# A change to a kernel

A Trainium2 kernel in raw Bass. Each change is traced through the code before it is run; then its result is given, and at the end why.

## The inputs

From the reference program:

~~~python
D_MODEL = 2048
BATCH = 1
SEQ = 256
DEPTH = 2
MIX_WIDTH = 2048
CONV_WIDTH = 1024
CONV_KERNEL = 31
MOBA_HEADS = 8
MOBA_HEAD_DIM = 128
MOBA_WIDTH = MOBA_HEADS * MOBA_HEAD_DIM
MOBA_BLOCK = 256
MOBA_TOPK = 3
MOBA_QCHUNK = 32
EVEN_IN = 3 * CONV_WIDTH + 4 * MOBA_WIDTH
DSA_HEADS = 16
DSA_HEAD_DIM = 128
DSA_WIDTH = DSA_HEADS * DSA_HEAD_DIM
Q_LORA = 512
KV_LORA = 256
IDX_HEADS = 16
IDX_DIM = 64
DSA_TOPK_MAX = 256
DSA_QCHUNK = 128
ODD_IN = Q_LORA + KV_LORA + IDX_DIM + IDX_HEADS + DSA_WIDTH
N_EVEN = (DEPTH + 1) // 2
N_ODD = DEPTH // 2
EPS = 1e-6
DEPTH_2 = 1
CHUNK = 64
GDN_HEAD_DIM = 128
GDN_WIDTH = D_MODEL // 2
GDN_HEADS = GDN_WIDTH // GDN_HEAD_DIM
SC_WIDTH = D_MODEL - GDN_WIDTH
GDN_CONV = 4
SC_CONV = 3
FFN_CONV = 3
N_MEM = 256
XATTN_HEADS = 4
XATTN_HEAD_DIM = D_MODEL // XATTN_HEADS
D_FF = ((8 * D_MODEL // 3 + 255) // 256) * 256
N_MIX_IN = 4 * GDN_WIDTH + 2 * GDN_HEADS + 3 * SC_WIDTH
_drawn_inputs = setup_inputs
def setup_inputs(seed=0):
    out = dict(first_inputs(seed))
    for name, value in second_inputs(seed + 1).items():
        if name != "x":
            out[name + "_2"] = value
    return out
def setup_inputs(seed=0):
    import zlib
    import numpy as np
    out = dict(_drawn_inputs(seed))
    spreads = {}
    factors = {'even_norm': 7.387,
     'even_b_glu': 8.0,
     'even_b_dw': 5.939,
     'even_conv_ln_g': 8.0,
     'even_conv_ln_b': 8.0,
     'even_b_pw': 6.928,
     'odd_norm': 4.069,
     'odd_q_norm': 5.566,
     'odd_kv_norm': 8.0,
     'odd_ik_ln_g': 5.506,
     'odd_ik_ln_b': 6.53,
     'mix_norm_2': 3.703,
     'gdn_out_norm_2': 34.821,
     'xattn_norm_2': 8.0,
     'mem_norm_2': 8.0,
     'ffn_norm_2': 21.149,
     'final_norm_2': 7.853}
    for name, (base, spread) in spreads.items():
        noise = np.random.default_rng([zlib.crc32(name.encode()), seed]).standard_normal(out[name].shape)
        drawn = base * np.exp(spread * noise) if base else spread * noise
        out[name] = jnp.asarray(drawn.astype(out[name].dtype))
    for name, factor in factors.items():
        out[name] = (out[name] * factor).astype(out[name].dtype)
    return out
~~~

## The kernel

This version passes the check below. Parts that the changes do not touch are left out, as marked.

~~~python
from contextlib import ExitStack, contextmanager
import numpy as np
import concourse.bass as bass
from concourse import mybir
F32 = mybir.dt.float32
F32R = mybir.dt.float32r
ACT = mybir.ActivationFunctionType
ALU = mybir.AluOpType
AX_X = mybir.AxisListType.X
P = 128
T = 256
TT = T // P
# ... lines 13 to 27 left out
GH = 8
# ... lines 29 to 36 left out
FFN_PARTS = [(0, 16), (16, 16), (32, 12)]
# ... lines 38 to 66 left out
    for p, (_, tiles) in enumerate(FFN_PARTS):
# ... lines 68 to 71 left out
        g.n0, g.s0, g.c0, g.d0, g.f0, g.w0 = n, st, c, paired, f, w
# ... lines 73 to 82 left out
class Chain:
    def __init__(self, eng, sem):
        self.eng, self.sem, self.n, self.reg = eng, sem, 0, None
    def count(self):
        return self.n if self.reg is None else self.n + self.reg
    def link(self, ins):
        self.n += 1
        ins.then_inc(self.sem, 1)
        self.eng.wait_ge(self.sem, self.count())
    @contextmanager
    def loop(self, first, end, step):
        n0 = self.n
# ... lines 95 to 100 left out
def param_rows(a):
# ... lines 102 to 116 left out
    for t, table in enumerate(tables):
        r = 0
        for name, src in table:
            cols[name] = t * P + r
            loads.append((t, r, name, src))
# ... lines 122 to 124 left out
    return loads, cols, len(tables)
class Steps:
    def __init__(self):
        self.count, self.place, self.order = {}, {}, []
# ... lines 129 to 135 stand in the diff
        def put(eng, *names):
# ... lines 137 to 144 stand in the diff
            ("cross", c), ("t_t", a), ("cross", d), ("t_t", b), ("v_turn", a, b), ("cross2", c), ("join", a),
# ... lines 146 to 160 stand in the diff
            ("join_c", b), ("join2_c", a, b), ("t_t_c", c), ("uw_c", a), ("t_t_c", d), ("uw_c", b), ("join_c", c),
            ("o_copy", a), ("join_c", d), ("o_copy", b), ("join2_c", c, d), ("o_square", (0,)), ("uw_c", c),
            ("o_root", (0,)), ("uw_c", d), ("o_copy", c, d), ("o_square", (1,)), ("o_root", (1,)))
    def add(self, eng, name, *key):
        self.count[eng] = self.count.get(eng, 0) + 1
        self.place[name, key] = (eng, self.count[eng])
        self.order.append((eng, name, key))
    def of(self, eng, first=0):
        return [(name, key) for e, name, key in self.order if e == eng][first:]
def build(nc, a, out):
    S = segments()
# ... lines 172 to 175 left out
    def place(name, shape, dt=F32, off=None):
        size = int(np.prod(shape[1:])) * (2 if dt == mybir.dt.bfloat16 else 4)
        if off is None:
            off, at[0] = at[0], (at[0] + size + 31) // 32 * 32
        assert base + off + size <= nc.sbuf_usable_end, (name, base + off + size - nc.sbuf_usable_end)
        return nc.alloc_sbuf_tensor_at(name, shape, dt, offset=base + off)
    KB = 1024
# ... lines 183 to 200 left out
    ident = place("ident", [P, P])
# ... lines 202 to 215 left out
    SCR = at[0]
    at[0] += 8 * KB + 256
    AR = at[0]
# ... lines 219 to 262 left out
    qkv = place("qkv", [P, 3 * GH, T], off=AR)
# ... lines 264 to 266 left out
    chp = place("chp", [P, PAD + T], off=SCR)
    mat = {}
    for i, (name, n) in enumerate((("triu", P), ("neg_u", P), ("strict_u", P), ("neg_bd", P), ("neg_c", CHUNK), ("eye_c", CHUNK))):
        mat[name] = place(name, [P, n], off=SCR + 2048 + i * 512)
    sm = {}
    for i, (name, k) in enumerate((("abt", TT * 16), ("beta", TT * GH), ("lg", TT * GH), ("at", TT * GH), ("sp", TT * GH),
                                   ("gcum", TT * GH), ("eg", TT * GH), ("dl", TT * GH), ("bg", TT * GH), ("alog", GH), ("dtb", GH))):
# ... lines 274 to 286 stand in the diff
                     "vb": halves["LL"], "kd": halves["PP"], "kbg": halves["PP"], "u": halves["RA"], "vn": halves["RA"],
                     "wT": halves["MM"], "P2s": halves["PP"], "P4s": halves["QQ"], "Ms": halves["QQ"]}
            if t:
                tiles["eg"] = tiles["qd"] = halves["eg"]
            for name, (pair_, k) in {"LT": ("LL", 0), "L": ("LL", 1), "P2": ("PP", 0), "P2T": ("PP", 1), "P4": ("QQ", 0),
                                     "P4T": ("QQ", 1), "M": ("QQ", 0), "MT": ("QQ", 1), "T0": ("QQ", 0), "XJ": ("QQ", 1),
                                     "R": ("RA", 0), "Aoff": ("RA", 1), "P8T": ("EE", 0), "DT": ("EE", 1), "WT": ("EE", 0),
# ... lines 294 to 299 stand in the diff
    o_std = place("o_std", [P, 2, GH], off=SCR + 7488)
    memin = place("memin", [P, TT, D], off=AR)
    xv = place("xv", [P, TT, D], off=AR)
    xv_hi = place("xv_hi", [P, TT, WIDE], F32R, off=STAGE)
    xv_lo = place("xv_lo", [P, TT, D], F32R, off=AR)
    xk = place("xk", [P, KT, T], off=AR + 16 * KB)
    xpt = place("xpt", [P, 2, TT, T], F32R, off=SCR + 4 * KB)
# ... lines 307 to 321 left out
    for _, tiles in FFN_PARTS:
# ... lines 323 to 331 left out
    ps = [nc.alloc_psum_tensor(f"ps{i}", [P, 512], F32) for i in range(8)]
    acc = ps[0:ACC]
    names = ["params_loaded", "tables_loaded", "tables_turned", "x_loaded00", "x_loaded01", "x_loaded10", "x_loaded11", "gain_loaded", "first_loaded", "second_loaded", "first_hi", "first_lo", "consts_ready", "rows_turned", "params_ready",
             "hi_ready", "lo_ready", "acc_ready", "drained", "summed", "gated", "posted",
             "row_ready", "emptied", "squared", "gained", "totalled", "std_ready", "rstd_ready", "scaled_dve", "scaled_act", "turned",
             "scaled_one", "based", "half_std", "half_rstd", "ht_hi", "ht_ready", "tiles_read", "agate_read", "hhi_ready", "h_ready", "x_normed", "gain1_loaded", "gain_out_loaded",
             "conv_tap", "bg_ready", "conv_total", "conv_mean", "conv_centred", "conv_sq", "conv_var", "conv_std", "conv_normed", "conv_silu",
             "scores_ready", "masked", "max_ready", "exp_done", "p_ready", "pt_turned", "pt_ready",
# ... lines 340 to 346 stand in the diff
    ukv_loaded = [nc.alloc_semaphore(f"ukv_loaded{i}") for i in range(UKV)]
    loaded = [nc.alloc_semaphore(f"ring_loaded{i}") for i in range(RING)]
    seg_of_chunk = {g.c0 + j: (g, j) for g in order for j in range(g.chunks)}
# ... lines 350 to 374 left out
    def emptied(g, units, add=0):
# ... lines 376 to 379 left out
        to, first = {"e_gt": (sig, 0), "e_gt1": (sig, 4), "e_bgate": (bg, 0), "e_agate": (ag, 0), "o_gate0": (gate, 0), "o_gate1": (gate, 8),
                     "g_z": (gz, 0)}[g.name]
# ... lines 382 to 418 left out
    def ffn_src(g, i, b):
        t0, _ = FFN_PARTS[int(g.name[-1])]
        return wview(a["w_ffn_up_2"][0], g)[:, :, bass.ds(i * 2 * P + b * D_FF + t0 * P, 2 * P)]
    steps = Steps()
    def after(eng, name, *key):
        e, n = steps.place[name, key]
        eng.wait_ge(sem["gdn_" + e], n)
# ... lines 426 to 440 left out
    def _(sp):
# ... lines 442 to 487 left out
    def _(pool):
        ch = Chain(pool, sem["pool_chain"])
# ... lines 490 to 492 left out
        ch.link(pool.affine_select(out=ident[:], in_=ident[:], compare_op=ALU.not_equal, fill=1.0, base=0,
                                   pattern=[[-1, P]], channel_multiplier=1))
# ... lines 495 to 513 left out
        pool.wait_ge(sem["acc_ready"], S["o_gate1"].n0 + 8)
# ... lines 515 to 517 left out
        pool.dma_start(gain1[:], a["final_norm"].unsqueeze(0).to_broadcast([P, D])).then_inc(sem["gain1_loaded"], 16)
        pool.wait_ge(sem["ht_ready"], KT * 3)
        def select(m, cols, pattern, base_, mult, fill=0.0, op=ALU.is_ge):
# ... lines 521 to 528 left out
        for name, base_, fill in (("triu", 0, 0.0), ("neg_u", 0, NEG), ("strict_u", -1, 0.0)):
# ... lines 530 to 532 left out
        for b in range(P // CHUNK):
            r = slice(b * CHUNK, (b + 1) * CHUNK)
            ch.link(pool.tensor_copy(mat["neg_c"][r], mat["neg_bd"][r, r]))
            ch.link(pool.tensor_copy(mat["eye_c"][r], ident[r, r]))
# ... lines 537 to 542 stand in the diff
            up = S[f"f_up{p}"]
            if p:
                down = S[f"f_down{p - 1}"]
                pool.wait_ge(sem["acc_ready"], down.n0 + down.units)
# ... lines 547 to 557 left out
        pool.wait_ge(sem["acc_ready"], last.n0 + last.units)
        pool.dma_start(gain_out[:], a["final_norm_2"].unsqueeze(0).to_broadcast([P, D])).then_inc(sem["gain_out_loaded"], 16)
# ... lines 560 to 565 left out
    def bank_x(t, hh):
        return ps[(2 + 2 * hh, 6 - 6 * hh)[t]]
    def bank_y(t, hh):
        return ps[(3 + 2 * hh, 7 - 6 * hh)[t]]
# ... lines 570 to 585 left out
    for norm_, g_ in BEHIND.items():
# ... lines 587 to 604 left out
    def _(pe):
        mm = nc.tensor.matmul
        def highs_first(g, n):
# ... lines 608 to 616 left out
            ins.then_inc(sem["acc_ready"], 1)
        def unit(g, j, n, i=None, rhs=None, tiles_ready=None, norm=None, read=None):
# ... lines 619 to 652 left out
            ins.then_inc(sem["acc_ready"], 1)
# ... lines 654 to 671 left out
        def wide_unit(g, j, cat, tiles_ready, act0, parts=range(TT), tile=None, piece=None):
# ... lines 673 to 697 left out
            if t == TT - 1 and piece in (None, 3):
                ins.then_inc(sem["acc_ready"], 1)
# ... lines 700 to 780 left out
        nc.tensor.transpose(ps[1][:, 0:GAIN], rows[0:GAIN, 0, :], ident[0:GAIN, 0:GAIN]).then_inc(sem["rows_turned"], 1)
        for _ in range(12):
# ... lines 783 to 954 left out
        tr = nc.tensor.transpose
        rows_ = [slice(b * CHUNK, (b + 1) * CHUNK) for b in range(P // CHUNK)]
        first, second = rows_
        def four(o, lhs, rhs):
            for i in range(4):
                ins = mm(o[:, i * P:(i + 1) * P], lhs(i), rhs(i), start=True, stop=True)
            return ins
# ... lines 962 to 977 left out
        def ab_turn():
# ... lines 979 to 982 left out
        def cumsum():
            pe.wait_ge(sem["masks_ready"], 1)
            after(pe, "log_decay")
            lg = sm["lg"]
            for t in range(TT):
                r = lg[:, t * GH:(t + 1) * GH]
                mm(ps[3][:, t * GH:(t + 1) * GH], mat["triu"][:], r, start=True, stop=True)
                ins = mm(ps[3][:, 16 + t * GH:16 + (t + 1) * GH], ones[:], r, start=True, stop=True)
            return ins
# ... lines 992 to 1010 stand in the diff
            after(pe, "a_t", t, hh)
            return chunks4(bank_x(t, hh), lambda i, r: gt[2 * t + hh]["AT"][r, i, r], eye)
        def pow2(t, hh):
            after(pe, "attn" if t else "low", t, hh)
            chunks4(bank_y(t, hh), small(t, hh, "LT"), small(t, hh, "L"), 0)
            return chunks4(bank_y(t, hh), small(t, hh, "L"), small(t, hh, "LT"), 1)
        def pow4(t, hh):
            after(pe, "pow2_c", t, hh)
# ... lines 1019 to 1022 left out
        def pow8(t, hh):
# ... lines 1024 to 1082 left out
        def o_state(t, hh):
# ... lines 1084 to 1087 left out
            for i in range(4):
                o = bank_y(t, hh)[:, i * P:(i + 1) * P]
                if t:
                    mm(o, gt[2 * t + hh]["qd"][:, i, :], state[:, 4 * hh + i, :], start=True, stop=False)
                ins = mm(o, gt[2 * t + hh]["attnT"][:, i, :], gt[2 * t + hh]["vn"][:, i, :], start=not t, stop=True)
            if t:
                return ins
            return four(bank_x(t, hh), tile(t, hh, "kd"), tile(t, hh, "vn"))
        def o_turn(t):
            after(pe, "o_scale", t)
# ... lines 1098 to 1104 stand in the diff
        def go(name, *key):
            code[name](*key).then_inc(sem["gdn_pe"], 1)
        def gdn_beside(s0):
            def also(j):
                s = s0 + j
                if s == 2:
# ... lines 1111 to 1126 stand in the diff
            go(name, *key)
        wide_seg("g_out", tiles_ready=H_GROUPS["gdn"], first=1, norm=4)
        pe.wait_ge(sem["ht_ready"], KT * norm_at[4] + 12)
        seg("x_k", norm=4)
# ... lines 1131 to 1202 left out
    def _(act):
        af = nc.scalar.activation
# ... lines 1205 to 1209 left out
        def split(g, j, n, i=None):
# ... lines 1211 to 1213 left out
            if i is not None or n >= WHL:
                act.wait_ge(sem["acc_ready"], kn - WHL + 1)
# ... lines 1216 to 1222 left out
        def drain(g, n, i=None):
# ... lines 1224 to 1226 left out
            act.wait_ge(sem["acc_ready"], kn + 1)
# ... lines 1228 to 1287 left out
        def drain_to(n1):
            for n in range(st["drained"], n1):
                drain(seg_of_unit[n][0], n)
            st["drained"] = max(st["drained"], n1)
        def late_silu(i):
            act.wait_ge(sem["posted"], S["g_qkv"].s0 + 4 * i + 4)
            v = qkv[:, bass.ds(4 * i, 4), :].rearrange("p a t -> p (a t)")
            af(v, v, ACT.Silu).then_inc(sem["qkv_silu"], 1)
        def seg(name, late=None, unrolled=False, tail=None):
            g = S[name]
            straight = g.units % 4 != 0 or g.name == "o_small" or unrolled or g.per_chunk > 2 or g.gated
            for j in range(g.units if straight else 4):
                split_to(g.n0 + j + 1)
                drain_to(g.n0 + j + 1 - LAG)
# ... lines 1302 to 1315 left out
        def section(name, ahead=WHL):
            drain_to(S[name].n0)
            split_to(min(S[name].n0 + ahead, UNITS))
        def group_done(g, c, t):
            if t == 0:
                act.wait_ge(sem["row_ready"], g.w0 + c + 1)
            else:
                act.wait_ge(sem["acc_ready"], g.n0 + 4 * c + 4)
# ... lines 1324 to 1328 left out
        def square(tile, which, t, c):
            if st["squared"] >= 2:
                act.wait_ge(sem["squared"], st["squared"] - 1)
            af(dump[:, st["squared"] % 2, :], tile, ACT.Square, scale=D ** -0.5, accum_out=part[:, which, t, c:c + 1]).then_inc(sem["squared"], 1)
# ... lines 1333 to 1341 left out
        def wide_seg(name, beside):
            g = S[name]
            for j in range(g.units):
                split_to(g.n0 + j + 1)
                drain_to(g.n0 + j + 1 - LAG)
# ... lines 1347 to 1350 left out
        def deviation(count, which=0):
            act.wait_ge(sem["totalled"], count)
            af(root[:, which, :], root[:, which, :], ACT.Sqrt, bias=eps[:]).then_inc(sem["std_ready"], 1)
# ... lines 1354 to 1362 left out
        def root_of(t, based, std, which=0):
            act.wait_ge(sem["squared"], st["squared"])
            act.wait_ge(sem["based"], based)
            af(root[:, 0, t:t + 1], part[:, which, t, 3:4], ACT.Sqrt, bias=so_far[:, which, t:t + 1]).then_inc(sem[std], 1)
        def halved_rows(k, roots, free, source):
            act.wait_ge(sem["rstd_ready"], roots)
            scaled(k, source, 1, 4)
            act.wait_ge(sem["acc_ready"], free.n0 + free.units)
            for p in range(8):
                hi(k, p)
        def halved_norm(k, roots, based, g, then):
            drain_to(S[then].n0)
# ... lines 1375 to 1386 left out
        def norm(k, source, roots, free):
# ... lines 1388 to 1390 left out
            for c in range(5):
                if c < 4:
                    scaled(k, row_of(source, c), c)
                if c >= 1:
# ... lines 1395 to 1398 left out
                    if c == 1 and free is not None:
                        act.wait_ge(sem["acc_ready"], free.n0 + free.units)
# ... lines 1401 to 1458 left out
        drain_to(agate.n0 + 6)
# ... lines 1460 to 1462 left out
        drain_to(agate.n0 + 7)
        functions_to("e_agate", 6)
        def conv_round(q):
            act.wait_ge(sem["agate_read"], q + 1)
            h_round(H_GROUPS["conv"] + q, 1, lambda _: conv[:, 4 * q:4 * q + 4],
                    lambda _: act.wait_ge(sem["conv_silu"], 4 * q + 4), 4 * q)
        def qe_round(q):
            if q == 0:
                act.wait_ge(sem["acc_ready"], agate.n0 + 8)
                act.wait_ge(sem["o_drained"], HEADS)
            h_round(H_GROUPS["qe"] + q, 1, lambda _: qe[:, 4 * q:4 * q + 4], lambda _: None, CT + 4 * q)
        def ya_round(q):
            if q == 0:
                act.wait_ge(sem["acc_ready"], pw.n0 + 8)
            h_round(H_GROUPS["ya"] + q, 1, lambda _: ya[:, 4 * q:4 * q + 4],
                    lambda _: act.wait_ge(sem["posted"], pw.s0 + 4 * q + 4), 4 * q)
# ... lines 1479 to 1485 left out
        for j in range(3):
            split_to(e_out.n0 + j + 1)
            drain_to(pw.n0 + 6 + j)
# ... lines 1489 to 1494 left out
        drain_to(S["o_gate0"].n0)
# ... lines 1496 to 1520 left out
        drain_to(S["o_gate1"].n0 - 2)
        split_to(S["o_gate1"].n0 + 1)
        drain_to(S["o_gate1"].n0)
        seg("o_gate1", index_beside)
        split_to(S["o_q"].n0 + 2)
        drain_to(S["o_q"].n0 - 2)
# ... lines 1527 to 1529 left out
        drain_to(S["o_q"].n0)
# ... lines 1531 to 1549 left out
        drain_to(S["o_out"].n0 - 2)
        ukt_copy(V_AHEAD)
        vk_copy(V_AHEAD - 1)
        drain_to(S["o_out"].n0)
# ... lines 1554 to 1583 left out
        drain_to(S["g_qkv"].n0)
# ... lines 1585 to 1605 left out
        flat4 = lambda t: t[:].rearrange("p a t -> p (a t)")
        def ab_exp():
            act.wait_ge(sem["gdn_loaded"], 32)
# ... lines 1609 to 1614 left out
        def cum_exp():
# ... lines 1616 to 1618 left out
        def to_last_exp():
            after(act, "to_last")
            return af(sm["dl"][:], sm["dl"][:], ACT.Exp)
        def l2_square(s):
            if s >= 1:
                after(act, "l2_scale", s - 1)
            else:
                act.wait_ge(sem["qkv_silu"], 6)
                after(act, "ab_turn")
            return af(l2[:], qkv[:, 2 * s:2 * s + 2, :], ACT.Square)
        def l2_root(s):
# ... lines 1630 to 1637 stand in the diff
        def copier(step, bank_, name):
            def go(t, hh):
                after(act, step, t, hh)
                return af(flat4(gt[2 * t + hh][name]), bank_(t, hh)[:], ACT.Copy)
            return go
        def small_copier(step, name):
            def go(t, hh):
                after(act, step, t, hh)
                return af(flat4(gt[2 * t + hh][name]), bank_x(t, hh)[:, 0:4 * CHUNK], ACT.Copy)
# ... lines 1647 to 1650 left out
        def t_t_c(t, hh):
            after(act, "t_t", t, hh)
            g_, o = gt[2 * t + hh], bank_x(t, hh)
# ... lines 1654 to 1675 left out
        def o_square(t):
# ... lines 1677 to 1679 left out
            for hh in range(2):
                ins = af(bank_x(t, hh)[:], flat(o_tok[:, 4 * hh:4 * hh + 4, :]), ACT.Square)
            return ins
        def o_root(t):
            after(act, "o_total", t)
            return af(o_std[:, t, :], o_std[:, t, :], ACT.Sqrt, bias=eps[:], scale=1.0 / P)
        code = dict(ab_exp=ab_exp, cum_exp=cum_exp, to_last_exp=to_last_exp, l2_square=l2_square, l2_root=l2_root,
                    decay_q=decay_q, decay=decay, pow2_c=copier("pow2", bank_y, "P2s"), pow4_c=copier("pow4", bank_x, "P4s"),
                    pow8_c=small_copier("pow8", "P8T"), d_turn_c=small_copier("d_turn", "DT"),
                    cross_c=copier("cross", bank_x, "Ms"), cross2_c=small_copier("cross2", "M2"), t_t_c=t_t_c, join_c=join_c,
                    join2_c=join2_c, uw_c=uw_c, o_copy=o_copy, o_square=o_square, o_root=o_root)
        def go(name, *key):
            code[name](*key).then_inc(sem["gdn_act"], 1)
        def gdn_beside(s0):
            def also(i, b):
# ... lines 1695 to 1697 left out
                if s in (6, 10, 11):
                    go({6: "ab_exp", 10: "cum_exp", 11: "to_last_exp"}[s])
                if 12 <= s <= 27:
                    go("l2_root" if s % 2 else "l2_square", (s - 12) // 2)
                if s == 31:
                    for hh in range(2):
                        go("decay", 0, hh)
            return also
# ... lines 1706 to 1715 stand in the diff
            if (name, key) == ("d_turn_c", (1, 1)):
                ysc_round(1)
            if (name, key) == ("join2_c", (0, 1)):
                roots_table()
            if (name, key) == ("uw_c", (1, 1)):
# ... lines 1721 to 1724 left out
        for q in range(2):
            after(act, "o_gate", 1)
            af(h_hi[:, 4 * q:4 * q + 4], qkv[:, 4 * q:4 * q + 4], ACT.Copy).then_inc(sem["hhi_ready"], 1)
# ... lines 1728 to 1749 left out
        for j in range(x_v.units):
            split_to(x_v.n0 + j + 1)
            drain_to(x_v.n0 + j + 1 - LAG)
# ... lines 1753 to 1794 left out
        for j in range(16):
# ... lines 1796 to 1798 left out
            drain_to(S["x_q"].n0 + j + 1 - LAG)
            heads_beside(j)
        def o_round(q):
            if q < 3:
                act.wait_ge(sem["tiles_read"], 3 + q + 1)
            else:
                act.wait_ge(sem["acc_ready"], S["x_q"].n0 + 16)
            act.wait_ge(sem["o_drained"], A_X + q + 1)
            af(h_hi[:, 4 * q:4 * q + 4], xk[:, 4 * q:4 * q + 4], ACT.Copy).then_inc(sem["hhi_ready"], 1)
        for q in range(3):
            split_to(S["x_out"].n0 + q + 1)
            query_round(12 + q)
            drain_to(S["x_q"].n0 + 14 + q)
# ... lines 1812 to 1823 left out
        for p in range(3):
# ... lines 1825 to 1836 left out
            for j in range(down.units):
                split_to(down.n0 + j + 1)
                drain_to(down.n0 + j + 1 - LAG)
# ... lines 1840 to 1858 left out
    def _(dve):
        ch = Chain(dve, sem["dve_chain"])
        tt, stt = nc.vector.tensor_tensor, nc.vector.scalar_tensor_tensor
# ... lines 1862 to 1864 left out
        def split(g, j, n, i=None):
# ... lines 1866 to 1868 left out
            if g.wide:
                size = g.kq * WIDE
                u0 = ((n - g.n0) % 2) * size
                tt(flat(wlo[slot])[:, 0:size], flat(ring[c % RING])[:, u0:u0 + size],
                   flat(whi[slot])[:, 0:size].bitcast(F32), ALU.subtract).then_inc(sem["lo_ready"], 1)
                return
            u0 = ((n - g.n0) % g.per_chunk) * P
            tt(wlo[slot][:, 0:g.kt, 0:m], chunk(c % RING, g)[:, :, u0:u0 + m],
               whi[slot][:, 0:g.kt, 0:m].bitcast(F32), ALU.subtract).then_inc(sem["lo_ready"], 1)
# ... lines 1878 to 1942 left out
        def seg(name, also=None, links=0, unrolled=False, sums_first=False):
# ... lines 1944 to 1963 left out
        def add(g, c):
            for t in range(TT):
                if t == 0:
                    dve.wait_ge(sem["row_ready"], g.w0 + c + 1)
                else:
                    dve.wait_ge(sem["acc_ready"], g.n0 + 4 * c + 4)
                v = x[:, t, c * WIDE:(c + 1) * WIDE]
                tt(v, v, pair(g, c)[t][:], ALU.add).then_inc(sem["emptied"], 1)
# ... lines 1972 to 1985 left out
        def total(squared, which=0):
            dve.wait_ge(sem["squared"], squared)
            return nc.vector.tensor_reduce(root[:, which, :], part[:, which], AX_X, ALU.add)
        def inverse(count, rstd, which=0):
            dve.wait_ge(sem["std_ready"], count)
            return nc.vector.reciprocal(rstd[:], root[:, which, :])
        def lo(k, p):
            b = turned_tiles(k, p)
            for kk in range(2):
                alone = k in HALVED and p == 0
                dve.wait_ge(sem["ht_hi"], KT * norm_at[k] + 2 * p + (kk + 1 if alone else 2))
                stt(h_lo[:, 2 * b + kk, :], turned(k, p, kk), col(NORMS[k], 2 * b + kk),
                    h_hi[:, 2 * b + kk, :].bitcast(F32), ALU.mult, ALU.subtract).then_inc(sem["ht_ready"], 1)
# ... lines 1999 to 2008 left out
        def add_row(g, t):
            if t == 0:
                dve.wait_ge(sem["row_ready"], g.w0 + 4)
            else:
                dve.wait_ge(sem["acc_ready"], g.n0 + 16)
            v = x[:, t, 3 * WIDE:]
            tt(v, v, pair(g, 3)[t][:], ALU.add).then_inc(sem["emptied"], 1)
        def base(squared, which=0):
# ... lines 2017 to 2028 left out
        def halved_norm(k, roots, halves, g, then):
# ... lines 2030 to 2032 left out
            inverse_of(0, "half_std", halves).then_inc(sem["half_rstd"], 1)
            dve.wait_ge(sem["half_rstd"], halves)
# ... lines 2035 to 2069 left out
        def h_rest(group0, q, source, tile0=0):
            dve.wait_ge(sem["hhi_ready"], group0 + q + 1)
            t = slice(tile0 + 4 * q, tile0 + 4 * q + 4)
            tt(h_lo[:, t], source, h_hi[:, t].bitcast(F32),
               ALU.subtract).then_inc(sem["h_ready"], 1)
# ... lines 2075 to 2089 left out
        def start_squares(t, cols, scratch, slot, count):
            v = x[:, t, cols]
            stt(scratch, v, 1.0, v, ALU.mult, ALU.mult, accum_out=part[:, 0, t, slot:slot + 1]).then_inc(sem["squared"], count)
# ... lines 2093 to 2155 left out
        def e_heads_beside(u0):
            taps = conv_taps(220, 7)
            def also(i, b):
# ... lines 2159 to 2175 left out
                if u_ == 13:
# ... lines 2177 to 2179 left out
                    tt(conv[:], conv[:], mean, ALU.subtract).then_inc(sem["conv_centred"], 1)
# ... lines 2181 to 2207 left out
        def key_beside(i, b):
# ... lines 2209 to 2231 left out
            if 4 * i + b == 6:
                dve.wait_ge(sem["hhi_ready"], H_GROUPS["cq"] + 1)
                tt(cq_lo[:], cq[:], cq_hi[:].bitcast(F32), ALU.subtract).then_inc(sem["h_ready"], 1)
# ... lines 2235 to 2276 left out
        tt(h_lo[:, 0:QT], cq[:], h_hi[:, 0:QT].bitcast(F32), ALU.subtract).then_inc(sem["h_ready"], 1)
# ... lines 2278 to 2287 left out
        def gate_rest(q):
# ... lines 2289 to 2291 left out
            tt(lo_, gate[:, 4 * q:4 * q + 4], hi_.bitcast(F32), ALU.subtract).then_inc(sem["h_ready"], 1)
# ... lines 2293 to 2316 left out
        def two_norms(t, squared, std, rstd, count):
# ... lines 2318 to 2320 left out
            stt(so_far[:, 1, t:t + 1], first, EPS, so_far[:, 1, t:t + 1], ALU.mult, ALU.add).then_inc(sem["based"], 1)
# ... lines 2322 to 2349 left out
        all4 = lambda m: m[:].unsqueeze(1).to_broadcast([P, 4, P])
        b4 = lambda bank_: bank_[:].rearrange("p (h c) -> p h c", h=4)
# ... lines 2352 to 2354 left out
        def ab_copy():
            after(dve, "ab_turn")
            dve.wait_ge(sem["gdn_loaded"], 32)
            ch.link(nc.vector.tensor_copy(sm["abt"][:], ps[2][:, 0:32]))
            return tt(t3("at"), t3("abt")[:, :, GH:2 * GH], sm["dtb"][:].unsqueeze(1).to_broadcast([P, TT, GH]), ALU.add)
        def log_decay():
            after(dve, "ab_exp")
            ch.link(stt(sm["lg"][:], sm["at"][:], 0.0, sm["sp"][:], ALU.max, ALU.add))
            return stt(t3("lg"), t3("lg"), -1.0, sm["alog"][:].unsqueeze(1).to_broadcast([P, TT, GH]), ALU.mult, ALU.mult)
        def to_last():
            after(dve, "cum_exp")
            return tt(sm["dl"][:], ps[3][:, 16:32], sm["gcum"][:], ALU.subtract)
# ... lines 2367 to 2372 stand in the diff
            ch.link(nc.vector.reciprocal(r, r))
            v = qkv[:, 2 * s:2 * s + 2, :]
            return stt(v, v, (P ** -0.5) if s < 4 else 1.0, r, ALU.mult, ALU.mult)
# ... lines 2376 to 2394 stand in the diff
        def a_t(t, hh):
            after(dve, "gram", t, hh)
            g_ = gt[2 * t + hh]
            ch.link(tt(g_["AT"][:], b4(bank_x(t, hh)), g_["DB"][:], ALU.mult))
            for r in rows_:
                ins = tt(g_["LT"][r], g_["AT"][r, :, r], mat["neg_c"][r].unsqueeze(1).to_broadcast([CHUNK, 4, CHUNK]), ALU.mult)
            return ins
        def attn(t, hh):
            after(dve, "gram", t, hh)
            g_ = gt[2 * t + hh]
            return tt(g_["attnT"][:], b4(query_bank(t, hh)), g_["dT"][:], ALU.mult)
        def low(t, hh):
            after(dve, "a_turn", t, hh)
            return tt(gt[2 * t + hh]["L"][:], s4(bank_x(t, hh)), all4c(mat["neg_c"]), ALU.mult)
        def aoff(t, hh):
            after(dve, "low", t, hh)
            g_ = gt[2 * t + hh]
            tt(g_["Aoff"][:], s4(bank_x(t, hh)), g_["L"][:], ALU.add)
            return tt(g_["R"][:], g_["L"][:], all4c(mat["eye_c"]), ALU.add)
        def inv(step):
            def go(t, hh):
                after(dve, step, t, hh)
                g_ = gt[2 * t + hh]
                return tt(g_["R"][:], g_["R"][:], s4(bank_y(t, hh)), ALU.add)
            return go
        def one_minus(t, hh):
            after(dve, "cross_c", t, hh)
            g_ = gt[2 * t + hh]
# ... lines 2423 to 2432 left out
        def w_sum(t, hh):
            after(dve, "w_t", t, hh)
            g_ = gt[2 * t + hh]
            return tt(g_["WT"][:], s4(bank_y(t, hh)), g_["IMT"][:], ALU.add)
        def v_new(t, hh):
            after(dve, "w_state", t, hh)
            g_ = gt[2 * t + hh]
# ... lines 2440 to 2448 left out
        def o_scale(t):
            after(dve, "o_root", t)
            r = o_std[:, t, :]
            ch.link(nc.vector.reciprocal(r, r))
            return tt(o_tok[:], o_tok[:], r.unsqueeze(2).to_broadcast([P, GH, P]), ALU.mult)
        def o_gate(t):
            dve.wait_ge(sem["gated"], S["g_z"].g0 + 8)
            after(dve, "o_turn", t)
            for hh in range(2):
# ... lines 2458 to 2464 stand in the diff
        def go(name, *key):
            code[name](*key).then_inc(sem["gdn_dve"], 1)
        def gdn_beside(s0):
            def also(i, b):
# ... lines 2469 to 2474 stand in the diff
                    for hh in range(2):
                        go("log_diff", 0, hh)
            return also
        dve.wait_ge(sem["x_normed"], 1)
        for t in range(TT):
            ch.link(nc.vector.tensor_scalar(x[:, t, :], x[:, t, :], tok_rstd1[:, t:t + 1], None, ALU.mult))
# ... lines 2481 to 2487 left out
        seg("g_b", gdn_beside(24), unrolled=True)
        post_to(S["g_b"].n0 + 6)
        for hh in range(2):
            go("beta_decay", 0, hh)
        post_to(S["g_b"].n0 + 7)
        dve.wait_ge(sem["acc_ready"], S["g_b"].n0 + 6)
        for hh in range(2):
# ... lines 2495 to 2506 stand in the diff
            if (name, key) == ("k_scale", (1, 1)):
                ysc_rest(1)
            if (name, key) == ("v_new", (1, 1)):
                split_to(S["g_out"].n0 + 1)
            if (name, key) == ("o_gate", (0,)):
                split_to(S["g_out"].n0 + 2)
        split_to(S["g_out"].n0 + 3)
        for q in range(2):
            dve.wait_ge(sem["hhi_ready"], H_GROUPS["gdn"] + q + 3)
            k = slice(4 * q, 4 * q + 4)
            tt(h_lo[:, k], qkv[:, k], h_hi[:, k].bitcast(F32), ALU.subtract).then_inc(sem["h_ready"], 1)
# ... lines 2518 to 2561 left out
        def query_rest(j):
            dve.wait_ge(sem["xq_rounded"], j + 1)
            tt(xq_lo[:, j % XT, :], xq[:, j % XT, :], xq_hi[:, j % XT, :].bitcast(F32), ALU.subtract).then_inc(sem["xq_split"], 1)
        def value_rest(h):
            dve.wait_ge(sem["xv_rounded"], h + 1)
            cols = slice(h * WIDE, (h + 1) * WIDE)
            tt(xv_lo[:, :, cols], xv[:, :, cols], xv_hi[:].bitcast(F32), ALU.subtract).then_inc(sem["xv_split"], 1)
        def xpt_rest(h):
            dve.wait_ge(sem["xpt_rounded"], h + 1)
            tt(flat(xpt[:, 1]), ps[4 + h % 2][:], flat(xpt[:, 0]).bitcast(F32), ALU.subtract).then_inc(sem["pt_ready"], 1)
# ... lines 2572 to 2627 left out
        def last_scaled(t):
            v = x[:, t, 3 * WIDE:]
            stt(v, v, tok_rstd[:, t:t + 1], gain_out[:, 3 * WIDE:], ALU.mult, ALU.mult).then_inc(sem["out_scaled_dve"], 1)
# ... lines 2631 to 2667 left out
~~~

## The check

Each version is built for the chip and then run in the instruction-level simulator with its race detector on. The run must end, and the outputs must be finite and agree with the reference within bounds. A version can fail by a data race, a semaphore race, a deadlock, NaN or inf, wrong values, a read of memory that it has not written, or a refusal by the build. The simulator fills memory that was never written with NaN and refuses most reads of bytes that still belong to an earlier tile.

## Change 1, to the kernel above

~~~diff
--- before.py
+++ after.py
@@ -129,7 +129,7 @@
         add = self.add
         add("pe", "ab_turn"), add("dve", "ab_copy"), add("act", "ab_exp"), add("dve", "log_decay")
         add("pe", "cumsum"), add("act", "cum_exp"), add("dve", "to_last"), add("act", "to_last_exp")
-        add("dve", "factors")
+        add("pe", "rows_turn"), add("dve", "factors"), add("dve", "rows_copy")
         for s in range(8):
             add("act", "l2_square", s), add("pe", "l2_sum", s), add("act", "l2_root", s), add("dve", "l2_scale", s)
         a, b, c, d = (0, 0), (0, 1), (1, 0), (1, 1)
@@ -137,8 +137,7 @@
             for name, *keys in names:
                 for key in keys:
                     add(eng, name, *key)
-        put("pe", ("log_rows", a, b), ("gram", a, b), ("log_rows", c), ("a_turn", a, b), ("log_rows", d), ("pow2", a, b),
-            ("gram", c), ("pow4", a), ("gram", d), ("pow4", b), ("a_turn", c), ("pow8", a), ("a_turn", d), ("pow8", b),
+        put("pe", ("gram", a, b), ("a_turn", a, b), ("gram", c), ("pow2", a, b), ("gram", d), ("pow4", a, b), ("a_turn", c), ("pow8", a), ("a_turn", d), ("pow8", b),
             ("pow2", c), ("inv8m", a), ("pow2", d), ("inv8m", b), ("pow4", c), ("d_turn", a), ("pow4", d), ("d_turn", b),
             ("k_turn", a, b), ("pow8", c), ("cross", a), ("pow8", d), ("cross", b), ("inv8m", c), ("cross2", a),
             ("inv8m", d), ("cross2", b), ("d_turn", c), ("w_t", a), ("d_turn", d), ("w_t", b), ("k_turn", c, d),
@@ -146,15 +145,15 @@
             ("cross2", d), ("join", b), ("w_t", c), ("join2", a), ("w_t", d), ("join2", b), ("v_turn", c, d),
             ("t_t", c), ("uw", a), ("t_t", d), ("uw", b), ("join", c), ("o_state", a), ("join", d), ("o_state", b),
             ("join2", c, d), ("uw", c, d), ("w_state", c, d), ("o_turn", (0,)), ("o_state", c, d), ("o_turn", (1,)))
-        put("dve", ("log_diff", a, b), ("beta_decay", a, b), ("a_t", a, b), ("attn", a, b), ("low", a, b),
-            ("log_diff", c), ("aoff", a), ("beta_decay", c), ("log_diff", d), ("aoff", b), ("beta_decay", d), ("a_t", c),
+        put("dve", ("log_diff", a, b), ("beta_decay", a, b), ("a_t", a, b), ("attn", a, b), ("log_diff", c, d), ("low", a, b),
+            ("aoff", a, b), ("beta_decay", c, d), ("a_t", c),
             ("inv2", a), ("a_t", d), ("inv2", b), ("low", c), ("attn", c), ("inv4", a), ("low", d), ("attn", d),
             ("inv4", b), ("aoff", c, d), ("inv8", a, b), ("qd", c), ("inv2", c), ("qd", d), ("inv2", d), ("k_scale", a, b),
             ("inv4", c), ("one_minus", a), ("inv4", d), ("one_minus", b), ("inv8", c, d), ("w_sum", a, b),
             ("k_scale", c, d), ("one_minus", c, d), ("v_scale", a, b), ("w_sum", c, d), ("v_scale", c, d),
             ("state", a, b), ("o_total", (0,)), ("o_scale", (0,)), ("v_new", c, d), ("o_gate", (0,)), ("o_total", (1,)),
             ("o_scale", (1,)), ("o_gate", (1,)))
-        put("act", ("decay", a, b), ("decay_q", c), ("decay", c), ("decay_q", d), ("pow2_c", a, b), ("decay", d),
+        put("act", ("decay", a, b), ("decay_q", c, d), ("decay", c, d), ("pow2_c", a, b),
             ("pow4_c", a, b), ("pow8_c", a, b), ("pow2_c", c, d), ("pow4_c", c), ("d_turn_c", a), ("pow4_c", d), ("d_turn_c", b),
             ("pow8_c", c), ("cross_c", a), ("pow8_c", d), ("cross_c", b), ("cross2_c", a, b), ("d_turn_c", c, d),
             ("cross_c", c), ("t_t_c", a), ("cross_c", d), ("t_t_c", b), ("cross2_c", c), ("join_c", a), ("cross2_c", d),
@@ -274,13 +273,15 @@
         sm[name] = place("g_" + name, [P, k], off=SCR + 5696 + i * 128)
     assert S["g_out"].n0 % WHL == 0
     W_OFF = RING * 16 * KB
-    gt = []
+    gt, rows_in = [], []
     for t in range(TT):
         for hh in range(2):
             off = W_OFF + hh * WHL * 8 * KB + t * 16 * KB
             halves = {}
-            for i, name in enumerate(("dT", "AT", "LL", "PP", "QQ", "RA", "EE", "MM")):
-                halves[name] = place(f"g{t}{hh}_{name}", [P, 4, P], off=off + i * 2 * KB)
+            rows_in.append(place(f"g{t}{hh}_rows", [P, 2, 4, P], off=off))
+            halves["dT"], halves["AT"] = rows_in[-1][:, 0], rows_in[-1][:, 1]
+            for i, name in enumerate(("LL", "PP", "QQ", "RA", "EE", "MM")):
+                halves[name] = place(f"g{t}{hh}_{name}", [P, 4, P], off=off + (i + 2) * 2 * KB)
             if t:
                 halves["eg"] = place(f"g{t}{hh}_eg", [P, 4, P], off=H_OFF + hh * 2 * KB)
             tiles = {"dT": halves["dT"], "attnT": halves["dT"], "DB": halves["AT"], "AT": halves["AT"], "TTr": halves["AT"],
@@ -294,6 +295,8 @@
                                      "M2": ("MM", 0), "IMT": ("MM", 1)}.items():
                 tiles[name] = flat(halves[pair_][:])[:, 4 * k * CHUNK:4 * (k + 1) * CHUNK].rearrange("p (h c) -> p h c", c=CHUNK)
             gt.append(tiles)
+    row_tiles = [place("gcum_rows", [P, P], off=SCR + 5120), place("beta_rows", [P, P], off=SCR + 7552)]
+    spread = nc.dram_tensor("gdn_spread", (2, TT * GH * P), F32, kind="Internal").ap()
     state = place("state", [P, GH, P], off=H_OFF + 4 * KB)
     l2 = place("l2", [P, 2, T], off=XSQ)
     o_tok = place("o_tok", [P, GH, P], off=XSQ)
@@ -340,7 +343,7 @@
              "o_ready", "o_drained", "out_scaled_dve", "out_scaled_act", "stored",
              "cq_sq", "cq_stat", "cq_std", "cq_normed", "ik_sq", "ik_var", "ik_std", "ckv_normed", "iw_turned", "iw_ready", "ik_normed", "ik_copied",
              "idx_ready", "relu_ready", "idx_added", "top_ready", "uk_turned", "ukt_ready", "vk_ready", "vk_drained",
-             "qkv_silu", "masks_ready", "gdn_pe", "gdn_act", "gdn_dve", "gdn_loaded",
+             "qkv_silu", "masks_ready", "gdn_pe", "gdn_act", "gdn_dve", "gdn_loaded", "rows_stored", "rows_spread",
              "mem_loaded", "mem_scaled", "xv_rounded", "xv_split", "xpt_rounded", "xk_rounded", "xk_split", "xq_rounded", "xq_split", "ffn_silu", "ffn_prod", "act_ready",
              "act_chain", "dve_chain", "pool_chain"]
     sem = {n: nc.alloc_semaphore(n) for n in names}
@@ -537,6 +540,14 @@
         pool.dma_start(sm["alog"][:], a["gdn_a_log_2"].to_broadcast([P, GH])).then_inc(sem["gdn_loaded"], 16)
         pool.dma_start(sm["dtb"][:], a["gdn_dt_bias_2"].to_broadcast([P, GH])).then_inc(sem["gdn_loaded"], 16)
         pool.memset(ones[0:1, 0:1], 1.0).then_inc(sem["masks_ready"], 1)
+        after(pool, "rows_copy")
+        for which in range(2):
+            pool.dma_start(spread[which].rearrange("(r c) -> r c", c=P), row_tiles[which][0:TT * GH, :]).then_inc(sem["rows_stored"], 16)
+        pool.wait_ge(sem["rows_stored"], 2 * 16)
+        for q in range(2 * TT):
+            pool.wait_ge(sem["acc_ready"], S["g_b"].n0 + 5 + 2 * (q // 2))
+            pool.dma_start(rows_in[q][:].rearrange("p w h c -> p w (h c)"), spread[:, q * 4 * P:(q + 1) * 4 * P].unsqueeze(0).to_broadcast([P, 2, 4 * P]))\
+                .then_inc(sem["rows_spread"], 16)
         pool.wait_ge(sem["h_ready"], H_GROUPS["gdn"] + 4)
         pool.dma_start(memin[:], a["mem_2"][0].rearrange("(t p) d -> p t d", p=P)).then_inc(sem["mem_loaded"], 16)
         for p, (_, tiles) in enumerate(FFN_PARTS):
@@ -992,19 +1003,19 @@
         def l2_sum(s):
             after(pe, "l2_square", s)
             return mm(ps[4][:], ones[:], l2[:].rearrange("p a t -> p (a t)"), start=True, stop=True)
-        def log_rows(t, hh):
+        def rows_turn():
+            after(pe, "cum_exp")
+            for which, name in enumerate(("gcum", "beta")):
+                ins = tr(ps[2][0:TT * GH, which * P:(which + 1) * P], sm[name][:], ident[:])
+            return ins
+        def qk(which, t, hh):
+            return lambda i: qkv[:, which * GH + 4 * hh + i, t * P:(t + 1) * P]
+        def gram(t, hh):
             after(pe, "l2_scale", 7)
             if t:
                 after(pe, "attn", 0, 1)
                 if hh:
                     pe.wait_ge(sem["posted"], S["g_b"].s0 + 8)
-            one = lambda name: lambda i: sm[name][:, t * GH + 4 * hh + i:t * GH + 4 * hh + i + 1].to_broadcast([P, P])
-            four(bank_x(t, hh), one("lg"), lambda i: mat["triu"][:])
-            return four(bank_y(t, hh), one("beta"), lambda i: ident[:])
-        def qk(which, t, hh):
-            return lambda i: qkv[:, which * GH + 4 * hh + i, t * P:(t + 1) * P]
-        def gram(t, hh):
-            after(pe, "beta_decay" if t else "log_diff", t, hh)
             four(bank_x(t, hh), qk(1, t, hh), qk(1, t, hh))
             return four(query_bank(t, hh), qk(1, t, hh), qk(0, t, hh))
         def a_turn(t, hh):
@@ -1098,7 +1109,7 @@
             for hh in range(2):
                 ins = turn4(bank_y(t, hh), lambda i: o_tok[:, 4 * hh + i, :])
             return ins
-        code = dict(ab_turn=ab_turn, cumsum=cumsum, l2_sum=l2_sum, log_rows=log_rows, gram=gram, a_turn=a_turn,
+        code = dict(ab_turn=ab_turn, cumsum=cumsum, rows_turn=rows_turn, l2_sum=l2_sum, gram=gram, a_turn=a_turn,
                     pow2=pow2, pow4=pow4, pow8=pow8, inv8m=inv8m, d_turn=d_turn, k_turn=k_turn, cross=cross, cross2=cross2,
                     w_t=w_t, t_t=t_t, v_turn=v_turn, join=join, join2=join2, uw=uw, w_state=w_state, o_state=o_state,
                     o_turn=o_turn)
@@ -1111,16 +1122,18 @@
                     go("ab_turn")
                 if s == 6:
                     go("cumsum")
+                if s == 8:
+                    go("rows_turn")
                 if 10 <= s <= 24 and s % 2 == 0:
                     go("l2_sum", (s - 10) // 2)
-                if s in (28, 30):
+                if s == 29:
                     for hh in range(2):
-                        go({28: "log_rows", 30: "gram"}[s], 0, hh)
+                        go("gram", 0, hh)
             return also
         seg("g_ab")
         for i, name in enumerate(("g_z", "g_c", "g_h", "g_b")):
             seg(name, also=gdn_beside(8 * i))
-        for name, key in steps.of("pe", 14):
+        for name, key in steps.of("pe", 13):
             if (name, key) == ("o_turn", (1,)):
                 after(pe, "o_gate", 0)
                 wide_unit(S["g_out"], 0, h_cat, H_GROUPS["gdn"], None)
@@ -1630,8 +1643,8 @@
             after(act, "l2_sum", s)
             return af(l2[:].rearrange("p a t -> p (a t)"), ps[4][:], ACT.Sqrt, bias=eps[:])
         def decay_q(t, hh):
-            after(act, "log_rows", t, hh)
-            return af(flat4(gt[2 * t + hh]["eg"]), bank_x(t, hh)[:], ACT.Exp)
+            act.wait_ge(sem["rows_spread"], 16 * 2 * (t + 1))
+            return af(gt[2 * t + hh]["eg"][:], gt[2 * t + hh]["dT"][:], ACT.Exp)
         def decay(t, hh):
             after(act, "log_diff", t, hh)
             return af(gt[2 * t + hh]["dT"][:], gt[2 * t + hh]["dT"][:], ACT.Exp)
@@ -1706,10 +1719,14 @@
         seg("g_ab")
         for i, name in enumerate(("g_z", "g_c", "g_h", "g_b")):
             seg(name, gdn_beside(8 * i), tail="g_z" if name == "g_c" else None)
+        drain_to(S["g_b"].n0 + 7)
+        for name in ("decay_q", "decay"):
+            for hh in range(2):
+                go(name, 1, hh)
         drain_to(S["g_b"].n0 + 8)
         def ysc_round(q):
             af(h_hi[:, CT + 4 * q:CT + 4 * q + 4], ysc[:, 4 * q:4 * q + 4], ACT.Copy).then_inc(sem["hhi_ready"], 1)
-        for name, key in steps.of("act", 21):
+        for name, key in steps.of("act", 25):
             go(name, *key)
             if (name, key) == ("d_turn_c", (0, 1)):
                 ysc_round(0)
@@ -2367,6 +2384,11 @@
         def factors():
             after(dve, "to_last_exp")
             return tt(sm["bg"][:], sm["beta"][:], sm["eg"][:], ALU.mult)
+        def rows_copy():
+            after(dve, "rows_turn")
+            for which in range(2):
+                ins = nc.vector.tensor_copy(row_tiles[which][0:TT * GH, :], ps[2][0:TT * GH, which * P:(which + 1) * P])
+            return ins
         def l2_scale(s):
             after(dve, "l2_root", s)
             r = l2[:]
@@ -2376,19 +2398,17 @@
         def log_diff(t, hh):
             if t:
                 after(dve, "decay_q", t, hh)
-            else:
-                after(dve, "log_rows", t, hh)
+            dve.wait_ge(sem["rows_spread"], 16 * 2 * (t + 1))
             dve.wait_ge(sem["masks_ready"], 1)
+            g_ = gt[2 * t + hh]
             for i in range(4):
                 c = t * GH + 4 * hh + i
-                ins = stt(gt[2 * t + hh]["dT"][:, i, :], bank_x(t, hh)[:, i * P:(i + 1) * P], sm["gcum"][:, c:c + 1], mat["neg_u"][:],
-                          ALU.subtract, ALU.add)
-            return ins
+                stt(g_["dT"][:, i, :], g_["dT"][:, i, :], sm["gcum"][:, c:c + 1], mat["neg_u"][:], ALU.subtract, ALU.add)
+            return tt(g_["DB"][:], g_["DB"][:], all4(mat["strict_u"]), ALU.mult)
         def beta_decay(t, hh):
             after(dve, "decay", t, hh)
             g_ = gt[2 * t + hh]
-            ch.link(tt(g_["DB"][:], g_["dT"][:], all4(mat["strict_u"]), ALU.mult))
-            return tt(g_["DB"][:], g_["DB"][:], b4(bank_y(t, hh)), ALU.mult)
+            return tt(g_["DB"][:], g_["dT"][:], g_["DB"][:], ALU.mult)
         def qd(t, hh):
             g_ = gt[2 * t + hh]
             return tt(g_["qd"][:], qkv[:, 4 * hh:4 * hh + 4, t * P:(t + 1) * P], g_["eg"][:], ALU.mult)
@@ -2458,7 +2478,7 @@
                 v, cols = slice(4 * hh, 4 * hh + 4), slice(t * P, (t + 1) * P)
                 ins = stt(qkv[:, v, cols], b4(bank_y(t, hh)), col("gdn_out"), gz[:, v, cols], ALU.mult, ALU.mult)
             return ins
-        code = dict(ab_copy=ab_copy, log_decay=log_decay, to_last=to_last, factors=factors, l2_scale=l2_scale,
+        code = dict(ab_copy=ab_copy, log_decay=log_decay, to_last=to_last, factors=factors, rows_copy=rows_copy, l2_scale=l2_scale,
                     log_diff=log_diff, beta_decay=beta_decay, a_t=a_t, attn=attn, qd=qd, aoff=aoff, low=low, inv2=inv("pow4"), inv4=inv("pow8"),
                     inv8=inv("inv8m"), one_minus=one_minus, k_scale=k_scale, v_scale=v_scale, w_sum=w_sum, v_new=v_new,
                     state=state_step, o_total=o_total, o_scale=o_scale, o_gate=o_gate)
@@ -2469,6 +2489,8 @@
                 s = s0 + 4 * i + b
                 if s in (6, 7, 10, 12):
                     go({6: "ab_copy", 7: "log_decay", 10: "to_last", 12: "factors"}[s])
+                if s == 12:
+                    go("rows_copy")
                 if 13 <= s <= 27 and s % 2:
                     go("l2_scale", (s - 13) // 2)
                 if s == 31:
@@ -2495,12 +2517,14 @@
             go("a_t", 0, hh)
         for hh in range(2):
             go("attn", 0, hh)
+        for hh in range(2):
+            go("log_diff", 1, hh)
         def ysc_rest(q):
             dve.wait_ge(sem["hhi_ready"], H_GROUPS["gdn"] + q + 1)
             k = slice(CT + 4 * q, CT + 4 * q + 4)
             tt(h_lo[:, k], ysc[:, 4 * q:4 * q + 4], h_hi[:, k].bitcast(F32), ALU.subtract).then_inc(sem["h_ready"], 1)
         post_to(S["g_b"].n0 + 8)
-        for name, key in steps.of("dve", 20):
+        for name, key in steps.of("dve", 23):
             go(name, *key)
             if (name, key) == ("k_scale", (0, 1)):
                 ysc_rest(0)
~~~

### Trace

1. The diff, hunk by hunk.
 - Steps: adds `rows_turn` (pe) and `rows_copy` (dve), drops `log_rows`, and reorders the three lists.
 - Tiles: `rows_in[q]`, `[P,2,4,P]`, covers the old `dT` and `AT` bytes. `row_tiles` go at SCR+5120 and SCR+7552. A DRAM tensor `spread` is new.
 - Semaphores: `rows_stored` and `rows_spread`.
 - Pool: two stores to `spread`, then four broadcast loads into `rows_in`, all four incrementing `rows_spread`.
 - PE: `rows_turn` into ps[2]; `gram` loses its `log_diff`/`beta_decay` wait; `gram` for t=0 moves to s=29; the resume index becomes 13.
 - ACT: `decay_q` reads `dT` after `rows_spread`. Four decay steps run before `drain_to(S["g_b"].n0 + 8)`; the resume index is 25.
 - DVE: `rows_copy`, an in-place `log_diff`, a shorter `beta_decay`, `log_diff` for t=1 moved early; the resume index is 23.

2. Do the step counts agree with the resume indices?
 - PE: ab_turn, cumsum and rows_turn make 3, eight l2_sum make 11, gram a,b make 13.
 - DVE: five, plus eight l2_scale make 13, then log_diff 15, beta_decay 17, a_t 19, attn 21, log_diff c,d 23.
 - ACT: 3, plus 16 make 19, decay a,b 21, decay_q c,d 23, decay c,d 25.
 - The ACT loop runs decay_q (1,0),(1,1) and then decay (1,0),(1,1), which is the `put` order. All three agree.

3. Does `rows_turn` deadlock at s=8? It waits for `cum_exp`, which ACT issues at s=10. There ACT has drained at most n0+11-LAG. The unchanged `l2_sum` 0 on PE at s=10 waits for `l2_square` 0 on ACT at s=12, the same distance of two units. `cum_exp` itself needs `cumsum`, issued on PE at s=6. No cycle shows.

4. Is ps[2] safe? `ab_copy` reads ps[2][:, 0:32]. `log_decay` follows it on DVE, `cumsum` follows that, `cum_exp` follows that, and `rows_turn` waits for `cum_exp`. Later `gram` (0,0) overwrites ps[2] after `l2_scale` 7, which follows `rows_copy` on DVE. Both ends are ordered.

5. Shapes and values. Transposing `[P,16]` with `ident` gives 16 rows by 128 at columns 0 and 128, 1 KiB in a 2 KiB bank. `spread[which]` holds row r = t*8+h at r*128. For q=2t+hh the slice q*512 to (q+1)*512 is rows t*8+4hh to +4, the right four heads. The old triu matmul gave the cumulative sum over tokens in every partition; `log_diff` still subtracts `gcum[:, c]`. `beta*strict_u` followed by `dT*DB` equals the old product. Values agree.

6. SBUF placement. `eye_c` starts at SCR+4608 and ends at 4864; `gcum_rows` is 5120 to 5632, below `sm` at 5696. The eleventh `sm` area ends at 7104. `o_std` is 7488 to 7552; `beta_rows` is 7552 to 8064, inside 8448. Other SCR tenants are in left-out lines.

7. Does PE still use the weight slots when Pool loads? `rows_in` for t=0 begins at slot 0 and for t=1 at +16 KiB, slot 2. With four slots and g_b.n0 a multiple of four, unit 4 last uses slot 0 and unit 6 slot 2. The waits are n0+5 and n0+7, so those reads have ended. The DRAM round trip is also ordered: `pool.wait_ge(sem["rows_stored"], 2 * 16)` is the full total of both stores.

8. Does `gram` for t=1 overtake a reader? It waits for `attn` (0,1), and for hh=1 also `posted`. The removed waits guarded PSUM log and beta rows, which no longer exist. `query_bank` is left out; nothing printed contradicts it.

9. What does `rows_spread` prove at 32? Pool runs:
 - q=0 and q=1: wait n0+5, each +16.
 - q=2 and q=3: wait n0+7, each +16.
 There is no wait on `rows_spread` between them. DVE's `log_diff` for t=0 waits for 16*2*1 = 32 and then reads `rows_in[0]` and `rows_in[1]`. Could q=2 increments arrive before that wait has passed? Ruling that out needs something making acc_ready n0+7 depend on `log_diff` (0,·).

10. That dependency is looked for. acc_ready n0+7 is the end of PE unit 6 of g_b. `log_diff` 0 is issued on DVE at s=31, the unit-7 place. PE's s=29 work is `gram` 0, which waits only for `l2_scale` 7 (DVE s=27); unit 6 does not need `log_diff` 0. So all four loads can be in flight while DVE still waits for 32. The Trainium skill's DMA page says each engine posts its own +1, Pool DMAs are not ordered at completion, and two in-flight DMAs sharing one semaphore let the later one's increments satisfy the wait for the earlier. For example, 16 from q=0, 10 from q=1 and 6 from q=2 give 32 with q=1 unfinished. The waits for 64 use the total and are sound; the wait for 32 is not.

11. `decay_q` t=1 writes `eg` at H_OFF. Is that still read by PE? Formerly it followed `log_rows` t=1, after every g_b unit. Now ACT waits only for n0+7 units and for `rows_spread` 64, itself gated by n0+7. Unit 7 may still run. If H_OFF is the start of `h_hi`, which g_b would stream, this is an unordered write against a PE read. The definition of H_OFF is left out, so this remains possible, not shown.

12. `log_diff` t=1 on DVE waits `decay_q` t=1, and ACT's `decay` waits it in turn. ACT issues both `decay_q` first, so no cycle forms.

13. Weighing. The partial wait at 32 on a semaphore fed by four unsequenced DMAs follows from printed lines on any schedule, and is met first, at s=31. The `eg` write before g_b unit 7 ends is second, as a possible data race. The forecast is a semaphore race on `rows_spread`.

Verdict before the run: it fails with a semaphore race (chance of passing: 21 in 100).

### Result

The version failed with a semaphore race.

~~~text
SemaphoreRace: Pool (I-942) increments semaphore 194:rows_spread from 32 to 48 and is not ordered after DVE (I-17913)'s wait for it >= 32, which can be met by Pool (I-938) (incremented it to 16), Pool (I-940) (incremented it to 32) and also by Pool (I-940) (incremented it to 32) and this update: on hardware the wait may pass after either.
~~~

## Trying a fix

Steps 9 and 10 found this fault: I-938 and I-940 are the loads q=0 and q=1, I-942 is q=2, and I-17913 is `log_diff`'s wait for 32. The q=2 load must start only after `rows_spread` reaches 32. Step 11's likely `eg` overlap is also guarded.

~~~diff
--- before.py
+++ after.py
@@ -547,4 +547,6 @@
         for q in range(2 * TT):
             pool.wait_ge(sem["acc_ready"], S["g_b"].n0 + 5 + 2 * (q // 2))
+            if q == 2:
+                pool.wait_ge(sem["rows_spread"], 2 * 16)
             pool.dma_start(rows_in[q][:].rearrange("p w h c -> p w (h c)"), spread[:, q * 4 * P:(q + 1) * 4 * P].unsqueeze(0).to_broadcast([P, 2, 4 * P]))\
                 .then_inc(sem["rows_spread"], 16)
@@ -1644,4 +1646,5 @@
             return af(l2[:].rearrange("p a t -> p (a t)"), ps[4][:], ACT.Sqrt, bias=eps[:])
         def decay_q(t, hh):
+            act.wait_ge(sem["acc_ready"], S["g_b"].n0 + 8)
             act.wait_ge(sem["rows_spread"], 16 * 2 * (t + 1))
             return af(gt[2 * t + hh]["eg"][:], gt[2 * t + hh]["dT"][:], ACT.Exp)
~~~

The third and fourth increments now follow both increments that a wait for 32 counts, so that wait is exact; 64 is still the total. The new Pool wait needs only loads already issued. The wait for `g_b.n0 + 8` puts the `eg` write behind unit 7, whose inputs appear not to depend on `decay_q`, so no cycle is expected. The remaining risk is a hidden overlap in left-out placements, in the SCR region or in `query_bank`. Chance of passing: 77 in 100.

The patched version failed with a data race.

~~~text
RaceCondition: Single-core race (core 0)
READ(g10_rows_142) without proper synchronization with prior op WRITE(g10_rows_142) which is DVE instruction #1199, but this READ is only synchronized with DVE instructions through #1194.
Prior Instruction I-17987 : DVE TensorTensor wait:S[gdn_act]>=24 out=[dt.float32@g10_rows_142_set+512:[[1024, 128], [1, 512]]] in=[dt.float32@g10_rows_142_set:[[1024, 128], [1, 512]], dt.float32@g10_rows_142_set+512:[[1024, 128], [1, 512]]] op=AluOpType.mult  update:S[gdn_dve]++1
Current Instruction I-17991 : DVE TensorTensor wait:S[gdn_pe]>=16 out=[dt.float32@g10_rows_142_set+512:[[1024, 128], [1, 512]]] in=[dt.float32@ps6_set:[[512, 128], [1, 512]], dt.float32@g10_rows_142_set+512:[[1024, 128], [1, 512]]] op=AluOpType.mult  update:S[dve_chain]++1
~~~

### A second try, on top of the first

The first fault is gone: the run now reaches the t=1 steps, and the race is one that it hid. I-17987 is `beta_decay` (1,0). It waits for `gdn_act` 24, which counts `decay` (1,0), and writes `DB`, the second half of `g10_rows`. I-17991 is the first product of `a_t` (1,0). It waits for `gdn_pe` 16, which is `gram` (1,0) as step 14 plus two, and reads `DB`. The kernel's `gram` for t=1 waited for `beta_decay`, so waiting for `gram` also proved that write. Change 1 removed that wait, and its `beta_decay` has no `ch.link`. Queue order alone does not complete a write before the next Vector read. A repair must order `a_t` behind `beta_decay`. Doing it in `a_t` keeps `gram` early and also covers t=0, where `gram` never waited for it.

~~~diff
--- before.py
+++ after.py
@@ -2417,4 +2417,5 @@
             return tt(g_["qd"][:], qkv[:, 4 * hh:4 * hh + 4, t * P:(t + 1) * P], g_["eg"][:], ALU.mult)
         def a_t(t, hh):
+            after(dve, "beta_decay", t, hh)
             after(dve, "gram", t, hh)
             g_ = gt[2 * t + hh]
~~~

`beta_decay` (t,hh) is issued on DVE before `a_t` (t,hh) in both places, so waiting for its `gdn_dve` count cannot block and makes `DB` complete before it is read. Both `a_t` calls of a t precede its `attn` calls, so the overwrite of `dT` also follows `beta_decay`'s reads. No semaphore total changes. What remains is another ordering that `gram` used to carry into left-out steps such as `pow4` or `query_bank`. Chance of passing: 80 in 100.

The patched version passed the check.

The patched version passes; it was not run on a chip. It cures both reported faults. It adds order: Pool's t=1 loads wait for the t=0 loads, and `decay_q` waits for unit 7. The unit-7 guard guesses at the left-out `H_OFF`, and no run tested it alone. The second try's "as step 14 plus two" does not show the count: `gram` (0,1) is 13, two `a_turn` follow, so `gram` (1,0) is 16.

## Why change 1 failed

The first rule comes from the message and from the Trainium skill's DMA page: a wait on a semaphore fed by several DMAs in flight can be met by a later DMA's increments. Before the change `log_diff` waited on no such DMA: for t=0 it read the `log_rows` product from PSUM behind `gdn_pe`.

A chip would be harmed. Each of the 16 engines posts its own +1, so 16 + 10 + 6 = 32 can arrive while q=1 is still landing, and `log_diff` can then read stale rows.

The second rule is that a read on the Vector engine needs a wait or an explicit drain that covers that engine's earlier write. The Trainium skill's VectorE page says that its pipeline drain does not make a same-engine read-after-write safe. Before the change, PE's wait for `beta_decay` at t=1 carried that order through `gram`.

The trace in hindsight. Steps 9 and 10 decided the forecast, and they hold. Step 6 puts the other SCR tenants in left-out lines, but `chp` at `SCR` and `xpt` at `SCR + 4 * KB` are printed, and the 4 KiB of `xpt` cover both row tiles; the result does not turn on this. Step 7 (four slots), step 11 (`H_OFF` under `h_hi`) and step 3's drain limit rested on left-out lines. Step 11's early `eg` write stays open: the patched version guards it, but no run shows that it fails without the guard. Step 8 fell short. It took the removed waits to guard only PSUM rows, while the t=1 wait on `beta_decay` also stood before `a_t`, which reads `DB`. The second run showed that its absence fails.

To carry over. When several DMAs share one semaphore, check each wait below the full total: every later DMA must be held back until the increments that the wait counts have arrived, or until the wait has passed, and a gate on other work such as `acc_ready` does so only if that work itself follows one of these. When a change removes a wait, list every later reader that relied on it, those on the writer's own engine included.
